# A change to a kernel

A Trainium2 kernel in raw Bass. Each change is traced through the code before it is run; then its result is given, and at the end why.

## The inputs

From the reference program:

~~~python
D_MODEL = 1024
BATCH = 1
SEQ = 256
DEPTH = 2
GRID_W = 64
CTX_LEN = 256
EPS = 1e-6
F32 = jnp.float32
SSD_HEADS = 8
SSD_HEAD_DIM = 64
SSD_INNER = SSD_HEADS * SSD_HEAD_DIM
SSD_GROUPS = 2
SSD_STATE = 128
SSD_CHUNK = 128
SSD_CONV = 3
SSD_GN = SSD_GROUPS * SSD_STATE
SSD_XB = SSD_INNER + SSD_GN
SSD_CONV_DIM = SSD_XB + SSD_GN
ATTN_HEADS = 8
ATTN_KV_HEADS = 2
ATTN_HEAD_DIM = 64
ATTN_Q_PER_KV = ATTN_HEADS // ATTN_KV_HEADS
ATTN_INNER = ATTN_HEADS * ATTN_HEAD_DIM
ATTN_KV_INNER = ATTN_KV_HEADS * ATTN_HEAD_DIM
ATTN_BLOCK = 128
ATTN_SCALE = ATTN_HEAD_DIM ** -0.5
ROPE_THETA = 10000.0
ROPE_AXIS_DIM = ATTN_HEAD_DIM // 2
HY_WIDTH = 512
HY_CONV = 3
HY_BANDS = 16
HY_EMB = 1 + 2 * HY_BANDS
HY_HIDDEN = 64
HY_FAST_DECAY_PCT = 0.3
HY_SLOW_DECAY_PCT = 1.5
HY_TARGET = 1e-2
D_MIX = SSD_INNER + ATTN_INNER + HY_WIDTH
D_FF = ((8 * D_MODEL // 3 + 255) // 256) * 256
N_MOD = 6
OFF_K = 0
OFF_V = OFF_K + ATTN_KV_INNER
OFF_XB = OFF_V + ATTN_KV_INNER
~~~

The reference program's inputs, by name, type and shape:

~~~text
x: float32 [1, 256, 1024]
c: float32 [1, 1024]
ctx: float32 [1, 256, 1024]
c_ctx: float32 [1024]
w_mod: float32 [2, 1024, 6144]
b_mod: float32 [2, 6144]
norm1_g: float32 [2, 1024]
w_in: float32 [2, 1024, 3856]
ssd_conv_w: float32 [2, 3, 1024]
ssd_conv_b: float32 [2, 1024]
ssd_a_log: float32 [2, 2, 8]
ssd_dt_bias: float32 [2, 2, 8]
ssd_d: float32 [2, 8]
ssd_norm_g: float32 [2, 512]
q_norm_g: float32 [2, 64]
k_norm_g: float32 [2, 64]
attn_norm_g: float32 [2, 512]
hy_conv_w: float32 [2, 3, 1536]
hy_conv_b: float32 [2, 1536]
hy_w1: float32 [2, 33, 64]
hy_b1: float32 [2, 64]
hy_freq: float32 [2, 64]
hy_w2: float32 [2, 64, 64]
hy_b2: float32 [2, 64]
hy_w3: float32 [2, 64, 1024]
hy_bias: float32 [2, 512]
hy_norm_g: float32 [2, 512]
w_out: float32 [2, 1536, 1024]
norm2_g: float32 [2, 1024]
w_gu: float32 [2, 1024, 5632]
w_down: float32 [2, 2816, 1024]
final_g: float32 [1024]
~~~

## The kernel

This version passes the check below. Parts that the changes do not touch are left out, as marked.

~~~python
import numpy as np
import concourse.bass as bass
from concourse import mybir
from contextlib import ExitStack
F32 = mybir.dt.float32
F32R = mybir.dt.float32r
ACT = mybir.ActivationFunctionType
ALU = mybir.AluOpType
AX_X = mybir.AxisListType.X
P = 128
D = 1024
L = 256
T = 2 * L
DEPTH = 2
KD = D // P
# ... lines 16 to 21 left out
MODB = 6 * KD
CW = 256
# ... lines 24 to 29 left out
W_IN = ([("xbc", OFF_XB + CW * i, i) for i in range(3)] + [("xbc", OFF_C, 3)]
        + [("z", OFF_Z + CW * i, i) for i in range(2)] + [("kv", OFF_K, 0)]
        + [("q", OFF_Q + CW * i, i) for i in range(2)]
        + [("hy", OFF_HY + CW * i, i) for i in range(6)])
FFN = [(0, 6), (6, 5)]
STAGES = [("in", 15, 15), ("out", 8, 4), ("gu0", 12, 12), ("down0", 8, 4), ("gu1", 10, 10), ("down1", 8, 4)]
def plan():
    at, g, q = {}, 0, 0
    for l in range(DEPTH):
        for name, chunks, pairs in STAGES:
            at[l, name] = (g, q)
            g, q = g + chunks, q + pairs
    return at
PLAN = plan()
LAST_CHUNK = PLAN[DEPTH - 1, "down1"][0] + 7
HALF = 4 * CW
SMALL_LOADS = 18
# ... lines 47 to 53 stand in the diff
def constants():
    f4 = np.float32
    i = np.arange(P)
    sq = np.zeros((P, 6, P), f4)
# ... lines 58 to 67 left out
    fwd = np.concatenate([cos, alt, sin[:, 1:], 0 * alt, sin[:, 1:P], alt, cos[:, 1:P]], axis=1)
    fwd = fwd.reshape(2, P, 6 * P).transpose(1, 0, 2)
    w = np.where(k == 0, 1.0, 2.0)
    inv = np.concatenate([(cos * w).T, alt.T, 2 * sin[:, 1:].T], axis=0) / (2 * L)
# ... lines 72 to 76 left out
    feats = np.concatenate([tl, np.cos(arg), -np.sin(arg)], axis=-1).T
# ... lines 78 to 86 left out
def backbone(nc, x, c, ctx_in, c_ctx, w_mod, b_mod, norm1_g, w_in, ssd_conv_w, ssd_conv_b, ssd_a_log,
# ... lines 88 to 90 left out
    with ExitStack() as stack:
        base = (nc.sbuf_base + 63) // 64 * 64
        KB = 1024
        def at(name, kb, shape, dt=F32):
            return nc.alloc_sbuf_tensor_at(name, [P] + shape, dt, offset=base + int(kb * KB))
        def sem(name):
            return stack.enter_context(nc.semaphore(name))
        xT = at("xT", 0, [KD, T])
        h_hi, h_lo = at("h_hi", 16, [KD, T], F32R), at("h_lo", 32, [KD, T], F32R)
        f_hi, f_lo = at("f_hi", 48, [12, T], F32R), at("f_lo", 72, [12, T], F32R)
        w_raw = at("w_raw", 96, [2, 8 * CW])
        w_hi, w_lo = at("w_hi", 112, [2, 8 * CW], F32R), at("w_lo", 128, [2, 8 * CW], F32R)
        m_raw = at("m_raw", 144, [2, 8 * CW])
# ... lines 104 to 110 left out
        c_fwd = at("c_fwd", 187, [2, 6 * P])
        c_inv = at("c_inv", 193, [NFREQ, L])
        c_rope = at("c_rope", 197, [2, 2, HD])
        vecT = at("vecT", 198, [DEPTH, NV])
# ... lines 115 to 133 stand in the diff
        t_filt = at("t_filt", 68, [2, D])
        t_mod = at("t_mod", 84, [4, 512])
        t_sum, t_diff = at("t_sum", 76, [2, 512]), at("t_diff", 80, [2, 512])
        sqr, hf = at("sqr", 48, [2, T]), at("hf", 52, [2, T])
# ... lines 138 to 140 left out
        stag = at("stag", 32, [DEPTH, 2, P])
        y_nat = at("y_nat", 16, [2, D])
        y_fin = at("y_fin", 32, [KD, L])
# ... lines 144 to 165 left out
        ps = stack.enter_context(nc.psum_tensor("ps", [P, 8, 512], F32))
        MOD, STAT = 4, 5
        ident, ones, trif, trib = (c_sq[:, i, :] for i in range(4))
# ... lines 169 to 173 left out
        m_full = [sem("m_full0"), sem("m_full1")]
        mod_done = sem("mod_done")
        consts_full, x_full, small_full, hyw_full = sem("consts_full"), sem("x_full"), sem("small_full"), sem("hyw_full")
        wdt_full, wdt_hi_done, wdt_split = sem("wdt_full"), sem("wdt_hi_done"), sem("wdt_split")
        out_stored = sem("out_stored")
        conv_init = sem("conv_init")
        ffn_hi, ffn_lo = sem("ffn_hi"), sem("ffn_lo")
# ... lines 181 to 187 stand in the diff
            "y_head_done", "state_ready", "yoff_psum", "xw_ready", "state_psum", "yoff_read", "y_gated", "y_rms", "y_normed",
            "feat_psum", "f_hi_ready",
            "head_ss", "head_rms", "heads_ready", "heads_transposed", "qkT_ready", "scores", "row_max",
# ... lines 191 to 194 left out
        class Program:
# ... lines 196 to 198 left out
            def sig(self, ins, name):
                self.made[name] = self.made.get(name, 0) + 1
                ins.then_inc(S[name], 1)
            def after(self, name, k=1):
                if k == 0:
                    return
                self.seen[name] = self.seen.get(name, 0) + k
                self.eng.wait_ge(S[name], self.seen[name])
# ... lines 207 to 226 left out
        def per_head(src, t, d):
            return src[:, t, 8 * d:8 * d + 8].unsqueeze(2).to_broadcast([P, 8, HD])
# ... lines 229 to 231 left out
        @block.sync
        def _(sp):
            sp.dma_start(x_nat[:, 0:2, :], x[0].rearrange("(t p) d -> p t d", p=P)).then_inc(x_full, 16)
# ... lines 235 to 246 stand in the diff
                    sp.wait_ge(w_lo_dve, step + (g - 1))
                sp.dma_start(w_raw[:, g % 2, 0:nk * CW].rearrange("p (k n) -> p k n", n=CW), src)\
                    .then_inc(w_full[g % 2], 16)
            def load_small(l):
                for dst, src in ((t_w1[0:33, :], hy_w1[l]), (t_w2[0:64, :], hy_w2[l]), (t_w3[0:64, :], hy_w3[l]),
                                 (hyc[0:64, 0:1], hy_b1[l].rearrange("(p o) -> p o", o=1)),
                                 (hyc[0:64, 1:2], hy_freq[l].rearrange("(p o) -> p o", o=1)),
                                 (hyc[0:64, 2:3], hy_b2[l].rearrange("(p o) -> p o", o=1)),
                                 (t_hyb[0:1, :], hy_bias[l].rearrange("(o n) -> o n", o=1)),
                                 (t_feats[0:33, :], k_feats), (t_decay[:], k_decay)):
                    sp.dma_start(dst, src).then_inc(hyw_full, 16)
                sp.dma_start(wdt[:], w_in[l].rearrange("(k p) n -> p k n", p=P)[:, :, OFF_DT:OFF_DT + 16])\
                    .then_inc(wdt_full, 16)
            def load_in(l, j):
                load_w(PLAN[l, "in"][0] + j, w_in[l].rearrange("(k p) n -> p k n", p=P)[:, :, W_IN[j][1]:W_IN[j][1] + CW], 8)
            for l in range(DEPTH):
                if l == 1:
                    for e in ("pe", "act", "dve"):
                        sp.wait_ge(reached[e], 4)
# ... lines 266 to 269 left out
                if l == 0:
                    load_in(0, 0)
                    load_in(0, 1)
                    for m in range(MODS_BEFORE + 1):
# ... lines 274 to 281 stand in the diff
                for j in range(8):
                    load_w(g + j, src[:, 6 * (j % 2):6 * (j % 2) + 6, (j // 2) * CW:(j // 2 + 1) * CW], 6)
                    if l == 0 and j == 1:
                        for mc in range(MODS_BEFORE + MODS_IN, m):
                            load_mod(mc)
                for part, (c0, n) in enumerate(FFN):
                    g = PLAN[l, f"gu{part}"][0]
                    src = w_gu[l].rearrange("(k p) n -> p k n", p=P)
# ... lines 290 to 298 stand in the diff
                        for j in range(4):
                            k0 = 2 * c0 + n * (j % 2)
                            load_w(g + j, src[:, k0:k0 + n, bass.ds(i * (2 * CW) + (j // 2) * CW, CW)], n, i * 4)
            sp.wait_ge(S["y_nat_ready"], 1)
            sp.dma_start(out[0].rearrange("(t p) d -> p t d", p=P), y_nat[:]).then_inc(out_stored, 16)
            sp.wait_ge(out_stored, 16)
        @block.gpsimd
        def _(pool):
            def split(g, step=0):
                pool.wait_ge(w_hi_done, step * 2 + (2 * g + 1))
                nc.gpsimd.tensor_tensor(w_lo[:, g % 2, 0:HALF], w_raw[:, g % 2, 0:HALF],
                                        w_hi[:, g % 2, 0:HALF].bitcast(F32), ALU.subtract).then_inc(w_lo_pool, 1)
            for l in range(DEPTH):
                pool.wait_ge(wdt_full, 16 * (l + 1))
                nc.gpsimd.tensor_copy(wdt_hi[:], wdt[:]).then_inc(wdt_hi_done, 1)
                pool.wait_ge(wdt_hi_done, l + 1)
                nc.gpsimd.tensor_tensor(wdt_lo[:], wdt[:], wdt_hi[:].bitcast(F32), ALU.subtract).then_inc(wdt_split, 1)
# ... lines 316 to 322 left out
                            split(g + j, i * body)
        @block.tensor
        def _(pe):
# ... lines 326 to 358 stand in the diff
                    pe.wait_ge(pair_free[q % 2], half + q // 2)
                b, s = 2 * (q % 2), g % 2
                if token_tiles is None:
                    for j in range(2):
                        o = ps[:, b + j, 0:n]
                        for k in range(nk):
                            w = slice(k * CW + j * P, k * CW + (j + 1) * P)
# ... lines 366 to 373 stand in the diff
                        tok = slice(t * P, (t + 1) * P)
                        for k in range(nk):
                            w = slice(k * CW, (k + 1) * CW)
# ... lines 377 to 387 stand in the diff
                    for j in range(4):
                        product(g0 + j, q0 + j // 2, j % 2 == 0, j % 2 == 1, nk, nk * (j % 2), n, f_hi, f_lo,
                                step=i * 4, half=i)
            def stats(n):
                for k in range(KD):
                    p.after("squares")
                    p.sig(mm(ps[:, STAT, 0:n], ones, sqr[:, k % 2, 0:n], start=(k == 0), stop=(k == KD - 1)), "square_summed")
            def to_features(nat, tiles):
                for f in range(4):
                    for t in range(tiles):
                        last = transpose(ps[:, f, t * P:(t + 1) * P], nat[:, t, f * P:(f + 1) * P], ident)
                    p.sig(last, "feat_psum")
            pe.wait_ge(consts_full, 64)
            pe.wait_ge(x_full, 32)
            for k in range(KD):
                if k >= 4:
                    p.after("xT_ready")
                for t in range(4):
                    last = transpose(ps[:, k % 4, t * P:(t + 1) * P], x_nat[:, t, k * P:(k + 1) * P], ident)
                p.sig(last, "x_transposed")
            for l in range(DEPTH):
# ... lines 409 to 411 left out
                p.sig(mm(ps[0:64, 6, 0:L], t_w1[0:33, :], t_feats[0:33, :], start=True, stop=True), "filt_psum")
                stats(T)
                p.after("sine_ready")
                p.sig(mm(ps[0:64, 7, 0:L], t_w2[0:64, :], t_h[0:64, 0, :], start=True, stop=True), "filt_psum")
                if l == 0:
                    pe.wait_ge(small_full, 16 * SMALL_LOADS)
                    for i in range(DEPTH):
                        transpose(ps[:, 6, i * NV:i * NV + NA], stag[0:NA, i, 0, :], ident[0:NA, 0:NA])
                        last = transpose(ps[:, 6, i * NV + NA:(i + 1) * NV], stag[0:NB, i, 1, :], ident[0:NB, 0:NB])
# ... lines 421 to 436 stand in the diff
                    for j in range(2):
                        last = mm(ps[:, 2 * t + j, :], t_h[0:64, 1, t * P:(t + 1) * P], t_w3[0:64, j * 512:(j + 1) * 512],
                                  start=True, stop=True)
                p.sig(last, "filt_psum")
                p.after("taps_ready")
                for b, col, src in ((0, 0, t_sum), (1, P, t_sum), (2, 4 * P, t_diff), (3, 3 * P, t_diff), (6, 5 * P, t_sum)):
                    for t in range(2):
                        last = mm(ps[:, b, :], c_fwd[:, t, col:col + P], src[:, t, :], start=(t == 0), stop=(t == 1))
                p.sig(last, "spectra_psum")
# ... lines 446 to 453 stand in the diff
                    last = mm(ps[0:16, 6, :], wdt_hi[:, k, :], h_lo[:, k, :], start=False, stop=(k == KD - 1))
                p.sig(last, "dt_psum")
# ... lines 456 to 469 stand in the diff
                    mm(ps[:, 6, t * 16:t * 16 + 8], trif, adt[:, t, 0:8], start=True, stop=True)
                    mm(ps[:, 6, t * 16 + 8:t * 16 + 16], trib, adt[:, t, 8:16], start=True, stop=True)
                    last = mm(ps[:, 6, 64 + t * 16:64 + t * 16 + 16], ones, adt[:, t, :], start=True, stop=True)
                p.sig(last, "cums_psum")
                for t in range(4):
                    for k in range(4):
                        transpose(ps[:, t, k * P:(k + 1) * P], xbc[:, k, t * P:(t + 1) * P], ident)
                    for k in range(2):
                        o = (t % 2) * GN + k * P
                        last = transpose(ps[:, 5 + 2 * (t // 2), o:o + P], xbc[:, 4 + k, t * P:(t + 1) * P], ident)
                    p.sig(last, "xs_transposed")
                p.after("xsn_ready", 4)
                for t in range(tiles):
                    for gr in range(2):
                        tok = slice(t * P, (t + 1) * P)
                        mm(ps[:, gr, tok], xbc[:, 4 + gr, tok], xbc[:, 6 + gr, tok], start=True, stop=True)
                p.after("bnat_ready")
                for t in range(tiles):
                    last = transpose(ps[0:16, 5, t * P:(t + 1) * P], cs[:, t, :], ident)
                p.sig(last, "g_cst_psum")
                p.after("g_cst_ready")
                for h in range(HEADS + 1):
                    if h > 0:
                        p.after("diff_ready")
                    if h < HEADS:
                        for d in range(2):
                            i = d * HEADS + h
                            last = mm(ps[:, 6 + d, 0:n], ident[0:16, i:i + 1].to_broadcast([16, P]), csT[0:16, 0:n],
                                      start=True, stop=True)
                        p.sig(last, "cum_rows")
                    if h > 0:
                        p.after("mt_ready")
                        hd = slice((h - 1) * HD, h * HD)
                        for t in range(tiles):
                            for d in range(2):
                                last = mm(ps[:, t, hd], mt[:, 2 * ((h - 1) % 2) + d, t * P:(t + 1) * P], xsn[:, t, hd],
                                          start=(d == 0), stop=(d == 1))
                        p.sig(last, "y_head_done")
                    if l == 0:
# ... lines 509 to 515 stand in the diff
                    for gr in range(2):
                        last = mm(ps[:, 5 + 2 * (u % 2), gr * 256:(gr + 1) * 256], bnat[:, t, gr * P:(gr + 1) * P],
                                  mt[:, u % 2, gr * 256:(gr + 1) * 256], start=True, stop=True)
                    p.sig(last, "state_psum")
# ... lines 520 to 522 left out
                for u, (d, s, _, reader) in enumerate(updates):
# ... lines 524 to 526 left out
                    if reader < tiles:
                        p.after("yoff_read", unread)
                        for gr in range(2):
                            last = mm(ps[:, 6, gr * 256:(gr + 1) * 256], xbc[:, 6 + gr, reader * P:(reader + 1) * P],
# ... lines 531 to 537 left out
                for t in range(4):
                    p.after("heads_ready")
                    if t < tiles:
                        for b in range(4):
                            transpose(ps[:, t % 2, b * P:(b + 1) * P], qkn[:, b * P:(b + 1) * P], ident)
                    p.sig(transpose(ps[:, 2 + t % 2, 0:P], qkn[:, 512:QKW], ident), "heads_transposed")
                    p.after("qkT_ready")
                units = [(t, u) for t in range(tiles) for u in range(8)]
                for i in range(len(units) + 2):
                    if i < len(units):
                        t, u = units[i]
                        j, b = u % 2, u // 2
                        k0, keys = (0, T) if t < 2 else (L, L)
# ... lines 551 to 558 stand in the diff
                        for kk in range(4 if t < 2 else 2):
                            last = transpose(ps[:, 2 + (i - 1) % 2, kk * P:(kk + 1) * P], prob[:, (i - 1) % 2, kk * P:(kk + 1) * P], ident)
                        p.sig(last, "probT_psum")
                    if i >= 2:
                        t, u = units[i - 2]
# ... lines 564 to 566 left out
                        p.after("probT_ready")
                        nk, v0 = (4, 0) if t < 2 else (2, 2)
                        o = ps[:, 6 + t % 2, (b + 4 * j) * HD:(b + 4 * j + 1) * HD]
                        for kk in range(nk):
# ... lines 571 to 578 stand in the diff
                p.barrier()
                for t in range(tiles):
                    for k in range(4):
                        last = transpose(ps[:, t, k * P:(k + 1) * P], hyv[:, k, t * P:(t + 1) * P], ident)
                    p.sig(last, "vx_transposed")
                p.after("vn_ready", tiles)
                for s in range(n // L):
                    for f in range(NFREQ):
                        for t in range(2):
                            last = mm(ps[:, f, :], c_fwd[:, t, f * P:(f + 1) * P], vn[:, 2 * s + t, :], start=(t == 0), stop=(t == 1))
                    p.sig(last, "spec_psum")
                    p.after("yspec_ready")
                    for cb in range(4):
                        for f in range(NFREQ):
                            last = mm(ps[:, CONV_BANK[cb], 0:L], yspec[:, f, cb * P:(cb + 1) * P], c_inv[:, f, :],
# ... lines 594 to 596 left out
                for k in range(4):
                    p.after("hy_sq")
                    p.sig(mm(ps[:, STAT, 0:n], ones, hsq[:, 0:n], start=(k == 0), stop=(k == 3)), "hy_summed")
                p.barrier()
                project(l, "out", 6, n)
# ... lines 602 to 614 stand in the diff
            stats(L)
            for k in range(KD):
                p.after("y_fin_ready")
                for t in range(2):
                    last = transpose(ps[:, (k // 4) * 2 + t, (k % 4) * P:(k % 4 + 1) * P], y_fin[:, k, t * P:(t + 1) * P], ident)
                p.sig(last, "y_fin_psum")
        @block.scalar
        def _(act):
# ... lines 623 to 631 left out
            for row, v, half in ((V_FIN, final_g, 0), (V_C - NA, c[0], 1), (V_CC - NA, c_ctx, 1)):
                loads.append((stag[row:row + 8, :, half, :],
                              v.rearrange("(j o p) -> j o p", o=1, p=P).to_broadcast([8, DEPTH, P])))
            for dst, v, cnt in ((bc16[:, :, 0, :], ssd_dt_bias.rearrange("l d h -> l (d h)"), 16),
                                (bc16[:, :, 1, :], ssd_a_log.rearrange("l d h -> l (d h)"), 16),
                                (bc16[:, :, 2, 0:8], ssd_d, 8), (qkg[:, :, 0, :], q_norm_g, HD), (qkg[:, :, 1, :], k_norm_g, HD)):
                loads.append((dst, v.rearrange("(o l) h -> o l h", o=1).to_broadcast([P, DEPTH, cnt])))
            assert len(loads) == SMALL_LOADS, len(loads)
            for dst, src in loads:
                act.dma_start(dst, src).then_inc(small_full, 16)
# ... lines 642 to 649 left out
            def modulate_h(l, which, n, k0=0, k1=KD):
                for k in range(k0, k1):
# ... lines 652 to 660 left out
                    p.sig(A(h_hi[:, k, 0:n], hm[:, k % 2, 0:n], ACT.Copy), "h_hi_ready")
                if k1 == KD:
                    p.after("h_ready", 2)
            def sine(i):
                p.after("arg_ready")
                p.sig(A(t_h[0:64, i, :], t_arg[0:64, :], ACT.Sin), "sine_ready")
# ... lines 667 to 670 left out
            def token_rms(nat, scratch, tiles, name):
                for t in range(tiles):
                    p.chain(A(scratch, nat[:, t, :], ACT.Square, accum_out=st4[:, t:t + 1]))
                p.chain(A(st4[:, 0:tiles], st4[:, 0:tiles], ACT.Ln, scale=1.0 / 512, bias=eps1[:, 0:1]))
# ... lines 675 to 683 stand in the diff
                    act.wait_ge(w_used, step + (g - 1))
                for a in (0, HALF):
                    A(w_hi[:, g % 2, a:a + HALF], w_raw[:, g % 2, a:a + HALF], ACT.Copy).then_inc(w_hi_done, 1)
            p.after("eps_ready")
            for k in range(KD):
                p.after("x_transposed")
                p.sig(A(xT[:, k, :], ps[:, k % 4, :], ACT.Copy), "xT_ready")
            for l in range(DEPTH):
# ... lines 692 to 695 left out
                if l == 0:
                    p.after("vec_transposed")
                    p.link(A(vecT[:].rearrange("p l v -> p (l v)"), ps[:, 6, 0:DEPTH * NV], ACT.Copy))
# ... lines 699 to 713 stand in the diff
                    modulate_h(1, 0, T, 2)
                g0, q0 = PLAN[l, "in"]
                waiting = None
# ... lines 717 to 722 stand in the diff
                        for jj in range(2):
                            blk = 2 * idx + jj
                            if kind == "xbc":
# ... lines 726 to 733 left out
                    if waiting is not None:
# ... lines 735 to 737 left out
                    waiting = (q, idx, T if idx < 3 else n) if kind == "xbc" else None
                    if kind == "z":
                        act.wait_ge(w_used, g + 1)
                        for bb in range(tiles // 2):
                            last = A(zs[:, 2 * bb:2 * bb + 2, idx * CW:(idx + 1) * CW],
# ... lines 743 to 746 left out
                p.chain(A(dmx[:], dab[:], ACT.Exp, scale=-1.0))
                p.sig(A(dt[:], dmx[:], ACT.Ln, bias=1.0), "softplus_tail")
# ... lines 749 to 758 left out
                for h in range(HEADS):
# ... lines 760 to 762 left out
                    if l == 0:
                        copy_row(MODS_BEFORE + MODS_IN + h)
# ... lines 765 to 769 left out
                p.chain(A(rs40[:], rs40[:], ACT.Ln, scale=1.0 / HD, bias=eps1[:, 0:1]))
                p.sig(A(rs40[:], rs40[:], ACT.Exp, scale=-0.5), "head_rms")
                for t in range(4):
                    p.after("heads_transposed")
                    if t < tiles:
                        A(qT[:, :, t * P:(t + 1) * P], ps[:, t % 2, :].rearrange("p (b n) -> p b n", b=4), ACT.Copy)
                    p.sig(A(kT[:, t * P:(t + 1) * P], ps[:, 2 + t % 2, 0:P], ACT.Copy), "qkT_ready")
                for i in range(8 * tiles):
# ... lines 778 to 781 left out
                    if i >= 2:
                        p.after("probT_psum")
                    if u == 0 and t >= 2:
# ... lines 785 to 792 stand in the diff
                round_features(l, 4, V_ATTG, n)
                p.barrier()
                for t in range(tiles):
                    p.after("vx_transposed")
                    p.sig(A(vn[:, t, :], ps[:, t, :], ACT.Copy), "vn_ready")
# ... lines 798 to 803 left out
                p.chain(A(hsq[:, 0:n], ps[:, STAT, 0:n], ACT.Ln, scale=1.0 / 512, bias=eps1[:, 0:1]))
# ... lines 805 to 809 left out
                def round_stage(stage):
                    g0 = PLAN[l, stage][0]
                    last = l == DEPTH - 1 and stage == "down1"
                    with act.Fori(0, 1 if last else 2) as i:
                        for j in range(4):
                            round_w(g0 + j + 2, i * 4, i * 2)
# ... lines 816 to 822 left out
                for part, (c0, cnt) in enumerate(FFN):
                    g0, q0 = PLAN[l, f"gu{part}"]
                    bg = 2 * (q0 % 2)
                    with act.Fori(0, cnt) as i:
                        round_w(g0 + 2, i * 2, i)
                        A(gate[:, :, 0:n], ps[:, bg:bg + 2, 0:n], ACT.Silu).then_inc(pair_free[q0 % 2], 1)
                        round_w(g0 + 3, i * 2, i)
                        act.wait_ge(pair_free[(q0 + 1) % 2], i + ((q0 + 1) // 2 + 1))
                        A(f_hi[:, bass.ds(i * 2, 2), 0:n], hidden[:, :, 0:n], ACT.Copy).then_inc(ffn_hi, 1)
# ... lines 832 to 835 left out
        def _(dve):
            V = nc.vector
# ... lines 838 to 852 left out
            def split_w(g, step=0):
                dve.wait_ge(w_hi_done, step * 2 + (2 * g + 2))
# ... lines 855 to 862 left out
            def read_mod(l, b0, b1):
                o = l * 2 * MODB
                src = ps[:, MOD, o:o + 2 * MODB].rearrange("p (b s) -> p b s", s=2)
# ... lines 866 to 868 left out
            def scale_mod(l, which):
                for s in range(2):
                    p.link(STT(out=amod[:, l, which, :, s], in0=modv[:, l, 24 * which + 8:24 * which + 16, s], scalar=1.0,
                               in1=vecT[:, l, V_N1 + 8 * which:V_N1 + 8 * which + 8], op0=ALU.add, op1=ALU.mult))
                p.settle()
            def residual(l, stage, gate_blk, n):
                g0, q0 = PLAN[l, stage]
                def two_pairs(i, splits):
                    for pr in range(2):
                        q = q0 + pr
                        b = 2 * (q % 2)
                        if splits > 2 * pr:
                            split_w(g0 + 2 * pr + 2, i * 4)
                        dve.wait_ge(w_used, i * 4 + (g0 + 2 * pr + 2))
                        for jj in range(2):
                            blk = 2 * pr + jj
                            for s in range(n // L):
                                res = xT[:, bass.ds(i * 4 + blk, 1), s * L:(s + 1) * L].rearrange("p o n -> p (o n)")
                                ins = STT(out=res, in0=ps[:, b + jj, s * L:(s + 1) * L],
                                          scalar=modv[:, l, bass.ds(i * 4 + (blk + gate_blk), 1), s:s + 1].rearrange("p o s -> p (o s)"),
                                          in1=res, op0=ALU.mult, op1=ALU.add)
                        ins.then_inc(pair_free[q % 2], 1)
                        if splits > 2 * pr:
                            split_w(g0 + 2 * pr + 3, i * 4)
                last = g0 + 7 == LAST_CHUNK
                with dve.Fori(0, 1 if last else 2) as i:
                    two_pairs(i, 4)
# ... lines 896 to 901 stand in the diff
                    dve.wait_ge(S["sine_ready"], 2 * l + 1)
                p.chain(TS(t_arg[0:64, :], ps[0:64, 6 + i, 0:L], hyc[0:64, 2 * i:2 * i + 1], hyc[0:64, 1:2], ALU.add, ALU.mult))
                p.chain(TS(t_k[0:64, :], t_arg[0:64, :], 0.15915494309189535, 12582912.0, ALU.mult, ALU.add))
                p.chain(TS(t_k[0:64, :], t_k[0:64, :], 12582912.0, None, ALU.subtract))
                for part in (6.28125, 1.9350051879882812e-03, 3.0199159819567e-07):
                    p.chain(STT(out=t_arg[0:64, :], in0=t_k[0:64, :], scalar=-part, in1=t_arg[0:64, :], op0=ALU.mult, op1=ALU.add))
                p.sig(TS(t_arg[0:64, :], t_arg[0:64, :], 3.1415925, -3.1415925, ALU.min, ALU.max), "arg_ready")
            for l in range(DEPTH):
# ... lines 910 to 912 left out
                if l == 0:
                    argument(l, 1)
                    p.after("cact_ready")
# ... lines 916 to 921 stand in the diff
                    split_w(0)
# ... lines 923 to 929 stand in the diff
                    normed(T, 0, 2)
                    argument(l, 1)
                p.after("filt_psum")
# ... lines 933 to 936 left out
                p.chain(V.memset(t_filt[0:1, 0, 512:1024], 0.0))
                p.link(TT(t_sum[:], t_filt[:, :, 0:512], t_filt[:, :, 512:1024], ALU.add))
                p.link(TT(t_diff[:], t_filt[:, :, 0:512], t_filt[:, :, 512:1024], ALU.subtract))
                p.settle()
                p.sig(TT(t_sum[0:1, 0, :], t_sum[0:1, 0, :], t_hyb[0:1, :], ALU.add), "taps_ready")
                p.own("taps_ready")
                normed(T, 2, 6)
                p.after("spectra_psum")
                V.tensor_copy(spec[:, 0:4, :], ps[:, 0:4, :])
                p.sig(V.tensor_copy(spec[:, 4, :], ps[:, 6, :]), "spec_ready")
                normed(T, 6)
                p.after("dt_psum")
                p.sig(V.tensor_copy(csT[0:16, :], ps[0:16, 6, :]), "dt_rows")
                p.after("dt_turned")
                p.link(TT(dtr[:], ps[:, 7, 0:64].rearrange("p (t i) -> p t i", i=16),
                          bc16[:, l, 0:1, :].to_broadcast([P, 4, 16]), ALU.add))
                g0, q0 = PLAN[l, "in"]
                blocks = l * 2 * CONV_CHUNKS
                for j, (kind, col, idx) in enumerate(W_IN):
# ... lines 956 to 981 left out
                    elif kind in ("kv", "q"):
                        dve.wait_ge(w_used, g + 1)
                        for bb in range(2 if kind == "kv" else tiles // 2):
                            src = ps[:, b + bb, :].rearrange("p (t n) -> p t n", t=2)
# ... lines 986 to 1086 left out
                for t in range(4):
# ... lines 1088 to 1099 left out
                    if t < 2:
# ... lines 1101 to 1104 left out
                        src = qk[:, t, :].rearrange("p (h a w d) -> p h a w d", a=2, w=2, d=16)
# ... lines 1106 to 1121 left out
                for i in range(8 * tiles + 2):
                    if i < 8 * tiles:
# ... lines 1124 to 1126 left out
                        p.sig(V.tensor_reduce(out=sm[:, 0, c8:c8 + 1], in_=ps[:, i % 2, 0:T if t < 2 else L], op=ALU.max,
                                              axis=AX_X, negate=True), "row_max")
# ... lines 1129 to 1155 left out
                for s in range(n // L):
                    p.after("spec_psum")
                    for f in range(2):
# ... lines 1159 to 1166 left out
                        ins = TT(yspec[:, 2 + f, :], yspec[:, 2 + f, :], prod[:, 1, :], ALU.add)
# ... lines 1168 to 1178 left out
                p.own("yhy_normed")
                for k in range(4):
                    p.after("f_hi_ready")
                    STT(out=f_lo[:, 8 + k, 0:n], in0=yhy[:, k, 0:n], scalar=vecT[:, l, V_HYG + k:V_HYG + k + 1],
# ... lines 1183 to 1189 stand in the diff
                p.barrier()
                normed(n)
                for part, (c0, cnt) in enumerate(FFN):
                    g0, q0 = PLAN[l, f"gu{part}"]
                    bu = 2 * ((q0 + 1) % 2)
                    f0 = ffn_at(l, part)
                    with dve.Fori(0, cnt) as i:
                        split_w(g0 + 2, i * 2)
                        dve.wait_ge(pair_free[q0 % 2], i + (q0 // 2 + 1))
                        dve.wait_ge(w_used, i * 2 + (g0 + 2))
                        TT(hidden[:, :, 0:n], gate[:, :, 0:n], ps[:, bu:bu + 2, 0:n], ALU.mult).then_inc(pair_free[(q0 + 1) % 2], 1)
                        split_w(g0 + 3, i * 2)
                        dve.wait_ge(pair_free[(q0 + 1) % 2], i + ((q0 + 1) // 2 + 1))
                        dve.wait_ge(ffn_hi, i + (f0 + 1))
                        TT(f_lo[:, bass.ds(i * 2, 2), 0:n], hidden[:, :, 0:n],
                           f_hi[:, bass.ds(i * 2, 2), 0:n].bitcast(F32), ALU.subtract).then_inc(ffn_lo, 1)
                        dve.wait_ge(ffn_lo, i + (f0 + 1))
                    residual(l, f"down{part}", 40, n)
                p.barrier()
            p.after("rstd_ready")
            for k in range(KD):
                p.chain(TT(hf[:, k % 2, 0:L], xT[:, k, 0:L], rstd[:, 0:L], ALU.mult))
                p.sig(TS(y_fin[:, k, :], hf[:, k % 2, 0:L], vecT[:, 0, V_FIN + k:V_FIN + k + 1], None, ALU.mult), "y_fin_ready")
            p.after("y_fin_psum", KD)
# ... lines 1214 to 1236 left out
~~~

## The check

Each version is built for the chip and then run in the instruction-level simulator with its race detector on. The run must end, and the outputs must be finite and agree with the reference within bounds. A version can fail by a data race, a semaphore race, a deadlock, NaN or inf, wrong values, a read of memory that it has not written, or a refusal by the build. The simulator fills memory that was never written with NaN and refuses most reads of bytes that still belong to an earlier tile. The race detector takes semaphore waits and drains, with what follows from them, as order. Queue order serves between TensorE's matmuls and transposes, except in the row-tile case below; on another engine it does not order a compute instruction's write after an earlier compute instruction's read, whatever the distance. It also counts as data races, when nothing orders them, two engines on one PSUM bank and 32-partition quadrant, reads included; two matmuls from different row tiles of one tiling mode into one bank and quadrant; and two Pool instructions in which different Q7 cores both read or both write the same 16 partitions, the cores being counted from each operand's start partition. A wait on an engine's compute instruction covers its earlier compute instructions. Most reads of SBUF or PSUM bytes last written under another tensor's name are refused, padding included.

## Change 1, to the kernel above

~~~diff
--- before.py
+++ after.py
@@ -47,7 +47,7 @@
 CONV_CHUNKS = sum(kind in ("xbc", "hy") for kind, _, _ in W_IN)
 CONV_BANK = (5, 6, 7, 0)
 MODS = DEPTH * MODB // 2
-MODS_BEFORE, MODS_IN, MODS_SSD, MODS_ATT = 9, 11, 8, 8
+MODS_BEFORE, MODS_IN, MODS_SSD, MODS_ATT = 9, 15, 8, 16
 PV_BEFORE = (0, 8 * T // P)
 def ffn_at(l, part):
     return l * sum(n for _, n in FFN) + sum(n for _, n in FFN[:part])
@@ -115,19 +115,19 @@
         modv = at("modv", 199.5, [DEPTH, MODB, 2])
         amod = at("amod", 200.25, [DEPTH, 2, KD, 2])
         qkg = at("qkg", 200.5, [DEPTH, 2, HD])
-        wdt = at("wdt", 201.5, [8, 16])
-        m_row = at("m_row", 201.5, [CW])
-        wdt_hi, wdt_lo = at("wdt_hi", 202, [8, 16], F32R), at("wdt_lo", 202.5, [8, 16], F32R)
-        bc16 = at("bc16", 203, [DEPTH, 3, 16])
-        cact = at("cact", 203.5, [KD, 2])
-        hyc = at("hyc", 203.625, [4])
-        (dtr, dab, dmx, dt, adt, cs, ncs, tot, wst, ecs, etot) = (
-            at(n, 203.75 + 0.25 * i, [4, 16]) for i, n in enumerate(
-                ("dtr", "dab", "dmx", "dt", "adt", "cs", "ncs", "tot", "wst", "ecs", "etot")))
-        st4 = at("st4", 206.5, [4])
-        sm = at("sm", 206.5625, [3, 16])
-        rs40 = at("rs40", 206.8125, [4, 10])
-        eps1 = at("eps1", 207, [1])
+        wdt, wdt_lo = at("wdt", 201.5, [8, 16]), at("wdt_lo", 201.5, [8, 16], F32R)
+        wdt_hi = at("wdt_hi", 202, [8, 16], F32R)
+        m_row = at("m_row", 202.5, [CW])
+        bc16 = at("bc16", 203.5, [DEPTH, 3, 16])
+        hyc, msel, eps1 = at("hyc", 203.875, [4]), at("msel", 203.890625, [2]), at("eps1", 203.8984375, [1])
+        cact = at("cact", 204, [KD, 32])
+        dtr, dt, adt, cs, ncs, tot, etot = (
+            at(n, 205 + 0.25 * i, [4, 16]) for i, n in enumerate(("dtr", "dt", "adt", "cs", "ncs", "tot", "etot")))
+        dab, ecs = at("dab", 206.75, [4, 16]), at("ecs", 206.75, [4, 16])
+        dmx, wst = at("dmx", 207, [4, 16]), at("wst", 207, [4, 16])
+        st4 = at("st4", 207.25, [4])
+        sm = at("sm", 207.3125, [3, 16])
+        rs40 = at("rs40", 207.5, [4, 10])
         t_w3, t_decay, t_hyb = at("t_w3", 168, [D]), at("t_decay", 172, [2, 512]), at("t_hyb", 176, [512])
         t_w1, t_w2, t_feats = at("t_w1", 182, [HD]), at("t_w2", 182.25, [HD]), at("t_feats", 182.5, [L])
         t_arg, t_k, t_h = at("t_arg", 64, [L]), at("t_k", 65, [L]), at("t_h", 66, [2, L])
@@ -181,7 +181,7 @@
         reached = {e: sem(f"{e}_reached") for e in ("pe", "act", "dve")}
         S = {name: sem(name) for name in (
             "x_transposed", "xT_ready", "vec_transposed", "cact_ready",
-            "eps_ready", "mod_rows_copied", "first_mods", "row_ready", "row_turned", "filt_psum", "spec_ready", "arg_ready", "sine_ready", "taps_ready", "spectra_psum",
+            "eps_ready", "cact_cleared", "msel_ready", "mod_rows_copied", "first_mods", "row_ready", "row_turned", "filt_psum", "spec_ready", "arg_ready", "sine_ready", "taps_ready", "spectra_psum",
             "squares", "square_summed", "rstd_ready", "hf_ready", "hm_ready", "h_hi_ready", "h_ready", "dt_psum", "dt_rows", "dt_turned",
             "dt_abs", "softplus_tail", "adt_ready", "cums_psum", "decays_arg", "xs_transposed", "xsn_ready",
             "bnat_ready", "g_cst_psum", "g_cst_ready", "cum_rows", "diff_ready", "decay_exp", "mt_ready",
@@ -235,12 +235,12 @@
             sp.dma_start(x_nat[:, 2:4, :], ctx_in[0].rearrange("(t p) d -> p t d", p=P)).then_inc(x_full, 16)
             for dst, src in ((c_sq, k_sq), (c_fwd, k_fwd), (c_inv, k_inv), (c_rope, k_rope)):
                 sp.dma_start(dst[:], src).then_inc(consts_full, 16)
-            def load_mod(m, i=0):
+            def load_mod(m):
                 if m >= 2:
-                    sp.wait_ge(mod_done, i * 2 + (m - 1))
+                    sp.wait_ge(mod_done, m - 1)
                 src = w_mod[m // 24].rearrange("(k p) n -> p k n", p=P)
                 sp.dma_start(m_raw[:, m % 2, :].rearrange("p (k n) -> p k n", n=CW),
-                             src[:, :, bass.ds(i * (2 * CW) + (m % 24) * CW, CW)]).then_inc(m_full[m % 2], 16)
+                             src[:, :, (m % 24) * CW:(m % 24 + 1) * CW]).then_inc(m_full[m % 2], 16)
             def load_w(g, src, nk, step=0):
                 if g >= 2:
                     sp.wait_ge(w_lo_pool, step + (g - 1))
@@ -274,8 +274,10 @@
                         load_mod(m)
                 for j in range(2, len(W_IN)):
                     load_in(l, j)
-                    if l == 0 and j <= MODS_IN:
+                    if l == 0:
                         load_mod(MODS_BEFORE + j - 1)
+                if l == 0:
+                    load_mod(MODS_BEFORE + MODS_IN - 1)
                 g = PLAN[l, "out"][0]
                 src = w_out[l].rearrange("(k p) n -> p k n", p=P)
                 m = MODS_BEFORE + MODS_IN + MODS_SSD + MODS_ATT
@@ -290,9 +292,6 @@
                     with sp.Fori(0, n) as i:
                         for j in range(2):
                             load_w(g + j, src[:, :, bass.ds(i * CW + (c0 * CW + j * DFF), CW)], 8, i * 2)
-                            if l == 0 and part == 0:
-                                load_mod(m + j, i)
-                    m += 2 * n
                     g = PLAN[l, f"down{part}"][0]
                     src = w_down[l].rearrange("(k p) n -> p k n", p=P)
                     with sp.Fori(0, 2) as i:
@@ -326,33 +325,22 @@
             mm, transpose = nc.tensor.matmul, nc.tensor.transpose
             p = Program(pe, "pe")
             h_at = [0]
-            def mod_step(m, step, i=0):
-                j, k = step // KD, step % KD
-                if step == 0:
-                    pe.wait_ge(m_full[m % 2], i * 16 + 16 * (m // 2 + 1))
-                last = mm(ps[:, MOD, bass.ds(i * 8 + (4 * m + 2 * j), 2)], m_raw[:, m % 2, k * CW + j * P:k * CW + (j + 1) * P],
-                          cact[:, k, :], start=(k == 0), stop=(k == KD - 1))
-                if step == 2 * KD - 1:
-                    last.then_inc(mod_done, 1)
-            def mods(first, chunks):
-                for m in range(first, first + chunks):
-                    for step in range(2 * KD):
-                        mod_step(m, step)
-            def row_step(m, k0, count):
-                if k0 == 0:
-                    pe.wait_ge(m_full[m % 2], 16 * (m // 2 + 1))
-                o = ps[0:2, 5, 0:CW]
-                for k in range(k0, k0 + count):
-                    last = mm(o, cact[:, k, :], m_raw[:, m % 2, k * CW:(k + 1) * CW], start=(k == 0), stop=(k == KD - 1))
-                if k0 + count == KD:
-                    last.then_inc(mod_done, 1)
+            def mod_rows(m, bank=5):
+                pe.wait_ge(m_full[m % 2], 16 * (m // 2 + 1))
+                c0 = (m % 2) * CW
+                for half in range(2):
+                    for j in range(4):
+                        k = 2 * j + half
+                        last = mm(ps[32 * j:32 * j + 32, bank, c0:c0 + CW], cact[:, k, :],
+                                  m_raw[:, m % 2, k * CW:(k + 1) * CW], start=(half == 0), stop=(half == 1))
+                last.then_inc(mod_done, 1)
             def turn_row(m):
                 p.after("row_ready")
                 for j in range(2):
                     i = 2 * m + j
-                    last = transpose(ps[:, MOD, 2 * i:2 * i + 2], m_row[0:2, j * P:(j + 1) * P], ident[0:2, 0:2])
+                    last = mm(ps[:, MOD, 2 * i:2 * i + 2], m_row[:, j * P:(j + 1) * P], msel[:], start=True, stop=True)
                 p.sig(last, "row_turned")
-            def product(g, q, first, final, nk, k0, n, hi, lo, step=0, half=0, token_tiles=None, mod=None):
+            def product(g, q, first, final, nk, k0, n, hi, lo, step=0, half=0, token_tiles=None):
                 pe.wait_ge(w_lo_pool, step + (g + 1))
                 pe.wait_ge(w_lo_dve, step + (g + 1))
                 if first and q >= 2:
@@ -366,8 +354,6 @@
                             mm(o, w_hi[:, s, w], hi[:, k0 + k, 0:n], start=first and k == 0, stop=False)
                             mm(o, w_hi[:, s, w], lo[:, k0 + k, 0:n], start=False, stop=False)
                             last = mm(o, w_lo[:, s, w], hi[:, k0 + k, 0:n], start=False, stop=final and k == nk - 1)
-                            if mod is not None and (j, k) != (1, KD - 1):
-                                mod_step(mod[0], j * KD + k, mod[1])
                 else:
                     for t in range(token_tiles):
                         o = ps[:, b + t // 2, (t % 2) * CW:(t % 2 + 1) * CW]
@@ -377,11 +363,7 @@
                             mm(o, hi[:, k, tok], w_hi[:, s, w], start=(k == 0), stop=False)
                             mm(o, hi[:, k, tok], w_lo[:, s, w], start=False, stop=False)
                             last = mm(o, lo[:, k, tok], w_hi[:, s, w], start=False, stop=(k == nk - 1))
-                            if mod is not None and t * KD + k < 2 * KD - 1:
-                                mod_step(mod[0], t * KD + k, mod[1])
                 last.then_inc(w_used, 1)
-                if mod is not None:
-                    mod_step(mod[0], 2 * KD - 1, mod[1])
             def project(l, stage, nk, n):
                 g0, q0 = PLAN[l, stage]
                 with pe.Fori(0, 2) as i:
@@ -421,16 +403,13 @@
                     p.sig(last, "vec_transposed")
                     p.after("cact_ready")
                     for m in range(8):
-                        pe.wait_ge(m_full[m % 2], 16 * (m // 2 + 1))
-                        for k in range(KD):
-                            last = mm(ps[0:2, m // 2, (m % 2) * CW:(m % 2 + 1) * CW], cact[:, k, :],
-                                      m_raw[:, m % 2, k * CW:(k + 1) * CW], start=(k == 0), stop=(k == KD - 1))
-                        last.then_inc(mod_done, 1)
+                        mod_rows(m, m // 2)
+                    p.after("msel_ready")
                     for b in range(4):
                         p.after("mod_rows_copied")
                         for j in range(4):
                             i = 4 * b + j
-                            last = transpose(ps[:, MOD, 2 * i:2 * i + 2], t_mod[0:2, b, j * P:(j + 1) * P], ident[0:2, 0:2])
+                            last = mm(ps[:, MOD, 2 * i:2 * i + 2], t_mod[:, b, j * P:(j + 1) * P], msel[:], start=True, stop=True)
                     p.sig(last, "first_mods")
                 p.after("sine_ready")
                 for t in range(2):
@@ -446,8 +425,8 @@
                 pe.wait_ge(wdt_split, l + 1)
                 p.after("spec_ready")
                 for k in range(KD):
-                    if l == 0 and k < MODS_BEFORE - 8:
-                        mods(8 + k, 1)
+                    if l == 0 and k == 0:
+                        mod_rows(8)
                     p.after("h_ready")
                     mm(ps[0:16, 6, :], wdt_hi[:, k, :], h_hi[:, k, :], start=(k == 0), stop=False)
                     mm(ps[0:16, 6, :], wdt_lo[:, k, :], h_hi[:, k, :], start=False, stop=False)
@@ -456,14 +435,18 @@
                 g0, q0 = PLAN[l, "in"]
                 for j, (kind, col, idx) in enumerate(W_IN):
                     wide = T if kind == "xbc" and idx < 3 else n
+                    if l == 0:
+                        turn_row(MODS_BEFORE - 1 + j)
+                        mod_rows(MODS_BEFORE + j)
                     product(g0 + j, q0 + j, True, True, 8, 0, wide, h_hi, h_lo,
-                            token_tiles={"z": tiles, "q": tiles, "kv": 4}.get(kind),
-                            mod=(MODS_BEFORE + j, 0) if l == 0 and j < MODS_IN else None)
+                            token_tiles={"z": tiles, "q": tiles, "kv": 4}.get(kind))
                     if j == 0:
                         p.after("dt_rows")
                         for t in range(4):
                             last = transpose(ps[:, 7, t * 16:(t + 1) * 16], csT[0:16, t * P:(t + 1) * P], ident[0:16, 0:16])
                         p.sig(last, "dt_turned")
+                if l == 0:
+                    turn_row(MODS_BEFORE + MODS_IN - 1)
                 p.barrier()
                 p.after("adt_ready")
                 for t in range(4):
@@ -509,7 +492,7 @@
                         if h > 0:
                             turn_row(MODS_BEFORE + MODS_IN + h - 1)
                         if h < HEADS:
-                            row_step(MODS_BEFORE + MODS_IN + h, 0, KD)
+                            mod_rows(MODS_BEFORE + MODS_IN + h)
                 def update_psum(u):
                     t = updates[u][2]
                     p.after("xw_ready")
@@ -551,8 +534,8 @@
                         row = slice(64 * j, 64 * j + 64)
                         p.sig(mm(ps[:, i % 2, 0:keys], qT[row, b, t * P:(t + 1) * P], kT[row, k0:k0 + keys],
                                  start=True, stop=True), "scores")
-                        if l == 0 and i % 4 < 3:
-                            row_step(MODS_BEFORE + MODS_IN + MODS_SSD + i // 4, 3 * (i % 4), min(3, KD - 3 * (i % 4)))
+                        if l == 0 and i % 2 == 0:
+                            mod_rows(MODS_BEFORE + MODS_IN + MODS_SSD + i // 2)
                     if 1 <= i <= len(units):
                         t, u = units[i - 1]
                         p.after("probs_ready")
@@ -571,8 +554,8 @@
                             last = mm(o, probT[:, i % 2, kk * P:(kk + 1) * P], v_nat[:, v0 + kk, j * HD:(j + 1) * HD],
                                       start=(kk == 0), stop=(kk == nk - 1))
                         p.sig(last, "pv_done")
-                    if l == 0 and i < len(units) and i % 4 == 3:
-                        turn_row(MODS_BEFORE + MODS_IN + MODS_SSD + i // 4)
+                    if l == 0 and i < len(units) and i % 2 == 1:
+                        turn_row(MODS_BEFORE + MODS_IN + MODS_SSD + i // 2)
                 p.after("o_ready", min(tiles, 2))
                 p.after("o_normed")
                 to_features(onat, tiles)
@@ -602,13 +585,11 @@
                 p.barrier()
                 stats(n)
                 p.after("h_ready", KD)
-                m = MODS_BEFORE + MODS_IN + MODS_SSD + MODS_ATT
                 for part, (c0, cnt) in enumerate(FFN):
                     g0, q0 = PLAN[l, f"gu{part}"]
                     with pe.Fori(0, cnt) as i:
                         for j in range(2):
-                            product(g0 + j, q0 + j, True, True, 8, 0, n, h_hi, h_lo, step=i * 2, half=i,
-                                    mod=(m + j, i) if l == 0 and part == 0 else None)
+                            product(g0 + j, q0 + j, True, True, 8, 0, n, h_hi, h_lo, step=i * 2, half=i)
                     pe.wait_ge(ffn_lo, ffn_at(l, part) + cnt)
                     project(l, f"down{part}", cnt, n)
                 p.barrier()
@@ -675,9 +656,10 @@
                 p.sig(A(st4[:, 0:tiles], st4[:, 0:tiles], ACT.Exp, scale=-0.5), name)
             def copy_row(m):
                 act.wait_ge(mod_done, m + 1)
-                if m > MODS_BEFORE + MODS_IN:
+                if m >= MODS_BEFORE:
                     p.after("row_turned")
-                p.sig(A(m_row[0:2, :], ps[0:2, 5, 0:CW], ACT.Copy), "row_ready")
+                c0 = (m % 2) * CW
+                p.sig(A(m_row[:], ps[:, 5, c0:c0 + CW], ACT.Copy), "row_ready")
             def round_w(g, step=0, half=0):
                 act.wait_ge(w_full[g % 2], half * 16 + 16 * (g // 2 + 1))
                 if g >= 2:
@@ -699,15 +681,17 @@
                     act.wait_ge(small_full, 16 * SMALL_LOADS)
                     p.link(A(bc16[:, :, 1, :], bc16[:, :, 1, :], ACT.Exp))
                     p.settle()
+                    p.after("cact_cleared")
                     A(cact[:, :, 0], vecT[:, 0, V_C:V_C + 8], ACT.Silu)
                     p.sig(A(cact[:, :, 1], vecT[:, 0, V_CC:V_CC + 8], ACT.Silu), "cact_ready")
                     sine(1)
                     round_w(0)
                     for b in range(4):
                         act.wait_ge(mod_done, 2 * b + 2)
-                        p.sig(A(t_mod[0:2, b, :], ps[0:2, b, :], ACT.Copy), "mod_rows_copied")
+                        p.sig(A(t_mod[:, b, :], ps[:, b, :], ACT.Copy), "mod_rows_copied")
                     round_w(1)
                     modulate_h(0, 0, T)
+                    copy_row(MODS_BEFORE - 1)
                 else:
                     modulate_h(1, 0, T, 0, 2)
                     sine(1)
@@ -717,6 +701,8 @@
                 for j, (kind, col, idx) in enumerate(W_IN):
                     g, q = g0 + j, q0 + j
                     b = 2 * (q % 2)
+                    if l == 0:
+                        copy_row(MODS_BEFORE + j)
                     round_w(g + 2)
                     if kind in ("xbc", "hy"):
                         act.wait_ge(w_used, g + 1)
@@ -785,8 +771,8 @@
                         p.after("o_ready")
                     p.sig(A(prob[:, i % 2, 0:keys], ps[:, i % 2, 0:keys], ACT.Exp, bias=sm[:, 0, c8:c8 + 1],
                             accum_out=sm[:, 1, c8:c8 + 1]), "probs_ready")
-                    if l == 0 and i % 4 == 2:
-                        copy_row(MODS_BEFORE + MODS_IN + MODS_SSD + i // 4)
+                    if l == 0 and i % 2 == 0:
+                        copy_row(MODS_BEFORE + MODS_IN + MODS_SSD + i // 2)
                 p.after("probT_psum", 2)
                 p.after("o_ready", min(tiles, 2))
                 token_rms(onat, prob[:, 0, :], tiles, "o_rms")
@@ -896,6 +882,7 @@
                 if last:
                     two_pairs(1, 2)
             p.sig(V.memset(eps1[:, 0:1], EPS), "eps_ready")
+            p.sig(V.memset(cact[:], 0.0), "cact_cleared")
             def argument(l, i):
                 p.after("filt_psum")
                 if i == 1:
@@ -916,6 +903,8 @@
                     p.link(TS(bc16[:, :, 1, :], bc16[:, :, 1, :], -1.0, None, ALU.mult))
                     p.link(TS(qkg[:, :, 0, :], qkg[:, :, 0, :], HD ** -0.5, None, ALU.mult))
                     p.settle()
+                    dve.wait_ge(consts_full, 64)
+                    p.sig(V.tensor_reduce(out=msel[:], in_=ident.rearrange("p (j c) -> p c j", c=32)[:, 0:2, :], op=ALU.add, axis=AX_X), "msel_ready")
                     p.after("first_mods")
                     read_mod(0, 0, 16)
                     scale_mod(0, 0)
@@ -923,7 +912,6 @@
                     split_w(1)
                     normed(T, 0, 2)
                 else:
-                    dve.wait_ge(mod_done, MODS)
                     read_mod(1, 0, MODB)
                     scale_mod(1, 0)
                     scale_mod(1, 1)
@@ -1183,7 +1171,6 @@
                         in1=f_hi[:, 8 + k, 0:n].bitcast(F32), op0=ALU.mult, op1=ALU.subtract)
                 p.barrier()
                 if l == 0:
-                    dve.wait_ge(mod_done, MODS_BEFORE + MODS_IN)
                     read_mod(0, 16, MODB)
                     scale_mod(0, 1)
                 residual(l, "out", 16, n)
~~~

### Trace

1. Hunks in order.
- `MODS_*` becomes 9, 15, 8, 16.
- The SBUF tail from 201.5 is laid out again: `wdt`/`wdt_lo`, `dab`/`ecs` and `dmx`/`wst` share bytes, `cact` is `[8,32]`, `msel` is new.
- Semaphores `cact_cleared` and `msel_ready` are added.
- `load_mod` loses its loop index. Chunk loads move into the `W_IN` loop and leave the FFN.
- PE: `mod_rows` replaces `mod_step`, `mods` and `row_step`, writing four 32-partition blocks of bank 5 (banks 0 to 3 for the first eight). `turn_row` multiplies by `msel` into bank 4.
- PE calls sit in `W_IN`, the SSD heads and attention (every two units).
- ACT: `copy_row` copies 128 partitions. Its calls are added.
- DVE: memset of `cact`, reduction into `msel`, and two `mod_done` waits removed.

2. Chunk count. `MODS` = 2*48/2 = 48, and 9+15+8+16 = 48. Attention must supply 16 chunks with `i % 2 == 0`; `PV_BEFORE = (0, 8 * T // P)` gives layer 0 32 units, so 16 chunks, 32 to 47. SP loads 0 to 9 first, then `load_mod(MODS_BEFORE + j - 1)` for j = 2..14 gives 10 to 22, then 23, then 24 to 47 under `range(MODS_BEFORE + MODS_IN, m)` with m = 48. Every chunk is loaded once, in order.

3. Arithmetic. Block j of `mod_rows` sums k = 2j and 2j+1, so j = 0..3 covers all eight. Stationary `cact[:, k, :]` has 32 columns, of which 0 and 1 hold data. The reduction of `"p (j c) -> p c j"` with c = 32, columns 0:2, sums four identity columns: `msel[p,c]` is 1 when p mod 32 = c. `m_row.T @ msel` then adds the four partial sums for each c. Values agree, and block 2m+j lands at columns 2i:2i+2 as before.

4. Are the zero columns and `msel` written before use? `V.memset(cact[:], 0.0)` signals `cact_cleared`. ACT waits before its two Silu writes, and PE waits on `cact_ready`. `msel` follows `dve.wait_ge(consts_full, 64)`, with four loads of 16. PE does `p.after("msel_ready")` before the first product with it. `t_mod` and `m_row` are now written on all 128 partitions, so the K = 128 products read nothing unwritten.

5. Accumulation bits. `start=(half == 0)` clears one bank's bits in the quadrants written. The four groups are in different quadrants, which the Trainium skill's PSUM page calls independent. Chunk m odd clears bits over the finished columns of chunk m even, not the data. Row tiles: every product of `mod_rows` and `turn_row` uses K = 128, so no two row tiles meet among them. Column starts 0/32/64/96 are positions the TensorE page lists. Whether the builder takes fp32 there without an explicit tile position is not shown.

6. Bank 5 and the first chunks. For m < 8, banks 0 to 3 were read by ACT's `xT` copies. `cact_ready` comes later in ACT's queue, so its wait covers them. `mod_rows(8)` into bank 5 follows `p.after("spec_ready")`; DVE signals that after `normed(T, 0, 2)`, which uses `rstd`, so the read of STAT is past. ACT's `copy_row(8)` waits `mod_done` 9; 8 >= 9 is false, so there is no `row_turned` wait.

7. `W_IN` by hand.
- j=0: PE `turn_row(8)` waits `row_ready` 1, then `mod_rows(9)` writes columns 256:512. ACT `copy_row(9)` waits `mod_done` 10 and `row_turned` 1.
- j=7: PE turns 15 and computes 16; ACT copies 16 on `mod_done` 17 and `row_turned` 8.
- j=14: PE turns 22, computes 23; ACT waits `row_turned` 15. After the loop `turn_row(23)` makes 16.

PE overwrites bank 5 only after `row_ready` of the previous copy, and ACT overwrites `m_row` only after its turn. No PSUM collision there. The other printed work uses banks 0 to 3, 6 and 7.

8. Can `W_IN` deadlock? PE at j needs chunk 9+j, loaded after `load_in(j+1)`, which waits for the split of weight chunk j-1. Product j-1 already needed that split. ACT's `round_w(j+2)` needs `load_in(j+2)`, preceded on SP by `load_mod(9+j)`, which waits `mod_done` 8+j, made at PE iteration j-2. ACT's `copy_row(9+j)` needs product j-1 issued, whose `pair_free` comes from readers of iteration j-3. Every edge points backwards. DVE waits `dt_turned` from PE j=0, which needs ACT past `modulate_h`, which needs `normed(T, 6)`, earlier on DVE. No cycle appears.

9. SSD heads. Bank 5 earlier held `xbc` and `cs` transposes. PE waits `bnat_ready` and `g_cst_ready` before the head loop, so the extra quadrants are free. `copy_row(24)` waits `row_turned` 16, matching step 7. The loop ends with `turn_row(31)` at h = 8, so the `state_psum` products in bank 5 follow the last copy.

10. Attention. Scores use banks 0 and 1, `probT` 2 and 3, `pv` 6 and 7. At i=0 PE issues `mod_rows(32)`; ACT signals `probs_ready` before `copy_row(32)`, so PE at i=1 passes that wait and reaches `turn_row(32)`. At i=16 chunk 40 behaves alike; at i=31 `turn_row(47)` closes. Turns are 8..47, 40 in all; waits by copies 9..47 number 39, in step.

11. Do the removed `mod_done` waits matter? `read_mod(0, 16, MODB)` sits after `p.barrier()` and the last PE write to MOD precedes PE's own barriers. `read_mod(1, ...)` comes later still. `Program.barrier`'s body is left out. DVE's first `read_mod` precedes its `normed`, on which ACT's `copy_row(8)` and so `turn_row(8)` depend, which separates the bank 4 read from the next write.

12. SBUF. `m_row` 202.5 to 203.5; `bc16` 384 bytes to 203.875; `hyc` 16 bytes, `msel` 8, `eps1` 4, each starting where the last ends; `cact` 204 to 205; seven tensors to 206.75; `rs40` ends at 212,480 + 160 = 212,640. The SBUF page gives about 208 KiB, 212,992 bytes, so 352 bytes remain for a base that is not printed. `msel` and `eps1` start at element-aligned offsets, 16 and 24 bytes past `hyc`. No write to `hyc` goes past its own columns, so it does not own their bytes.

13. Aliases. `wdt_lo` is written in place: the subtract reads `wdt` while its bytes bear that name, and PE reads `wdt_lo` after `wdt_split`. The layer 1 reload waits `reached` 4 from PE, ACT and DVE. `dab` and `dmx` end with the `Exp` and `Ln` before `softplus_tail`; `ecs` and `wst` belong to the decays after `cums_psum`, which needs `adt_ready`. Their writers are left out.

14. Weighing. No fault is established. The riskiest new access is the 128-partition `mod_rows` write to bank 5 beside ACT's copy, closed by `p.after("row_ready")` in `turn_row` before the next chunk. Residual doubts are the builder's view of fp32 column tiles, the unseen base, and the hidden writers of `ecs` and `wst`. The forecast is a pass.

Verdict before the run: it passes the check (chance of passing: 77 in 100).

### Result

The version was refused by the build.

~~~text
AssertionError: SBUF tensor msel_78 offset=225296 not aligned to 32
  line 1221, in kernel: backbone(nc, *args)
  line 122, in backbone: hyc, msel, eps1 = at("hyc", 203.875, [4]), at("msel", 203.890625, [2]), at("eps1", 203.8984375, [1])
  line 95, in at: return nc.alloc_sbuf_tensor_at(name, [P] + shape, dt, offset=base + int(kb * KB))
~~~

## Trying a fix

The builder refuses `msel` at byte 225296, which is not a multiple of 32. Change 1 places it at 203.890625 KB, byte 208784, so `base` is 16512, itself a multiple of 32. `msel` starts only 16 bytes past `hyc`, and 208784 leaves 16 modulo 32. The new packed line set this off by treating the tensors' 16 and 8 bytes as their spacing. `eps1`, at 203.8984375 KB or byte 208792, leaves 24 and would be refused next. A repair can start each on a 32-byte step. The 128 bytes between the end of `bc16` at 203.875 and `cact` at 204 suffice: 203.875, 203.90625 and 203.9375. Keeping them there moves no other tensor. The other printed offsets of the new tail are already multiples of 32 bytes.

~~~diff
--- before.py
+++ after.py
@@ -120,5 +120,5 @@
         m_row = at("m_row", 202.5, [CW])
         bc16 = at("bc16", 203.5, [DEPTH, 3, 16])
-        hyc, msel, eps1 = at("hyc", 203.875, [4]), at("msel", 203.890625, [2]), at("eps1", 203.8984375, [1])
+        hyc, msel, eps1 = at("hyc", 203.875, [4]), at("msel", 203.90625, [2]), at("eps1", 203.9375, [1])
         cact = at("cact", 204, [KD, 32])
         dtr, dt, adt, cs, ncs, tot, etot = (
~~~

The starts become bytes 208768, 208800 and 208832 past `base`, all multiples of 32, and the last tensor ends before `cact` at 208896. No space is added: `rs40` still ends at 212640, or 229152 with `base`, below 229376. The build stopped before any instruction, so the four column tiles of `mod_rows`, the in-place `wdt_lo` and the hidden writers of `ecs` and `wst` remain untested. Their order holds where printed, so a pass is likelier than not. Chance of passing: 77 in 100.

The patched version passed the check.

The run confirms that the new starts satisfy the builder and that the version then meets the check. It does not test the two moves apart, so the refusal foretold for `eps1` rests on arithmetic, and the patched version was not run on a chip. The patch cures the fault for the check, adds no order and gives up no part of the change. The spare bytes after `rs40` would also have held both tensors.

## Why change 1 failed

Called as in this kernel's `at`, `alloc_sbuf_tensor_at` takes an SBUF tensor only at an offset that is a multiple of 32 bytes; the rule comes from the message. The Trainium skill's SBUF page asks only that an operand start at a multiple of its element size, which is a looser rule. Before the change, the printed `at` constants were all multiples of 1/16 KiB, and `base` is rounded to 64, so every printed offset was a multiple of 64 bytes.

On a chip. The build refuses this version, so no program exists and nothing reaches a chip.

The trace in hindsight. Step 12 went wrong. It wrote that "`msel` and `eps1` start at element-aligned offsets, 16 and 24 bytes past `hyc`", so it had the right numbers and closed them on the operand rule of the SBUF page, assuming that the allocator asks no more. The printed code gave a warning: `base` is rounded with `// 64 * 64`, and the old tail kept even the small `hyc` and `eps1` in slots of their own. The two new offsets were the only printed ones to break that spacing. No printed line before the message states the 32-byte rule.

The room in step 12 can now be closed: with the base that the message gives, 224 bytes remain between the end of `rs40` and the end of the 224 KiB. The trace's other grounds, among them the counts of chunks, turns and row copies, agree on a recount, and the passing of the patched version supports them.

To carry over. When a change packs small tensors at hand-written SBUF offsets with `alloc_sbuf_tensor_at`, work out every new offset in bytes and check that it is a multiple of 32; element alignment alone does not satisfy this builder.
